# A change to a kernel

A Trainium2 kernel in raw Bass. Each change is traced through the code before it is run; then its result is given, and at the end why.

## The inputs

From the reference program:

~~~python
D_MODEL = 1024
BATCH = 1
SEQ = 256
DEPTH = 2
HEAD_DIM = 64
POOL_WIDTH = D_MODEL // 4
POOL_WINDOWS = (2, 4, 8, 16)
N_POOL_GROUPS = len(POOL_WINDOWS)
POOL_GC = POOL_WIDTH // N_POOL_GROUPS
ATTN_WIDTH = D_MODEL - POOL_WIDTH
N_ATTN_HEADS = ATTN_WIDTH // HEAD_DIM
DIL_PATTERNS = ((128, 1), (512, 4), (2048, 16))
HEADS_PER_PATTERN = N_ATTN_HEADS // len(DIL_PATTERNS)
ROT_DIM = HEAD_DIM // 4
ROPE_THETA = 500000.0
BLK = 128
D_FF = 4 * D_MODEL
PLE_DIM = 256
EPS = 1e-6
DEPTH_2 = 1
GRID_W = 64
CTX_LEN = 256
DN_HEADS = 4
DN_DK = 128
DN_DV = 128
DN_KEY = DN_HEADS * DN_DK
DN_VAL = DN_HEADS * DN_DV
DN_CONV = 3
CHUNK = 64
SC_WIDTH = 512
SC_CONV = 3
FN_GROUPS = 4
FN_GROUP_DIM = 128
FN_WIDTH = FN_GROUPS * FN_GROUP_DIM
N_BRANCH = 3
D_FF_2 = ((8 * D_MODEL // 3 + 255) // 256) * 256
IN_SIZES = (2 * DN_KEY + DN_VAL, DN_VAL, 4 * DN_HEADS, 3 * SC_WIDTH, FN_WIDTH)
N_IN = 2 * DN_KEY + DN_VAL + DN_VAL + 4 * DN_HEADS + 3 * SC_WIDTH + FN_WIDTH
def setup_inputs(seed=0):
    out = dict(first_inputs(seed))
    for name, value in second_inputs(seed + 1).items():
        if name != "x":
            out[name + "_2"] = value
    return out
def setup_inputs(seed=0):
    import zlib
    import numpy as np
    out = dict(_drawn_inputs(seed))
    spreads = {}
    factors = {'norm1': 4.89,
     'pool_scale': 5.317,
     'norm3': 200.0,
     'ctx_2': 34.408,
     'c_ctx_2': 52.512,
     'norm1_g_2': 6.743,
     'dn_onorm_g_2': 178.795,
     'b_gate_2': 8.0,
     'norm2_g_2': 64.0,
     'final_g_2': 28.112,
     'norm2': 7.203,
     'dn_a_log_2': 3.393,
     'dn_dt_bias_2': 3.375,
     'w_fn_out_2': 3.956}
    for name, (base, spread) in spreads.items():
        noise = np.random.default_rng([zlib.crc32(name.encode()), seed]).standard_normal(out[name].shape)
        drawn = base * np.exp(spread * noise) if base else spread * noise
        out[name] = jnp.asarray(drawn.astype(out[name].dtype))
    for name, factor in factors.items():
        out[name] = (out[name] * factor).astype(out[name].dtype)
    return out
~~~

## The kernel

This version passes the check below. Parts that the changes do not touch are left out, as marked.

~~~python
from contextlib import ExitStack
import numpy as np
import concourse.bass as bass
from concourse import mybir
F32 = mybir.dt.float32
F32R = mybir.dt.float32r
I32 = mybir.dt.int32
ALU = mybir.AluOpType
ACT = mybir.ActivationFunctionType
AX = mybir.AxisListType
P = 128
T = 256
TT = T // P
D = 1024
KT = D // P
# ... lines 16 to 39 left out
MOD_PAIRS = 6 * D // 512
MOD_CHUNKS = 2 * MOD_PAIRS
# ... lines 42 to 44 left out
LATE_MODS = 8
# ... lines 46 to 101 left out
    put("sib", sib.reshape(P, -1))
    tt = np.arange(TT)[None, :, None] * P + np.arange(P)[:, None, None]
    ang = TWO_PI * ((tt * t[None, None, :]) % T) / T
    put("dft_cos", (np.cos(ang) / np.sqrt(T)).reshape(P, -1))
    put("dft_nsin", (-np.sin(ang) / np.sqrt(T)).reshape(P, -1))
    ang = TWO_PI * ((p * f) % P) / P
    put("dft_ch", np.concatenate([np.cos(ang), np.sin(ang)], 1) / np.sqrt(P))
    return a.astype(np.float32)
LAYER_VECS = (("norm1", KT), ("norm2", KT), ("norm3", KT), ("pool_scale", 2))
LV = sum(n for _, n in LAYER_VECS)
TILE_A = (("final_norm", KT), ("norm1_g_2", KT), ("norm2_g_2", KT), ("final_g_2", KT),
          ("b_gate_2", 24), ("c_2", KT), ("c_ctx_2", KT))
TILE_B = (("b_mod_2", 48), ("dn_conv_w_2", 36), ("sc_conv_w_2", 12), ("dn_onorm_g_2", 1))
def vec_columns():
    out, at = {}, DEPTH * LV
    for name, n in TILE_A:
        out[name] = at
        at += n
    rows_a = at
    for name, n in TILE_B:
        out[name] = at
        at += n
    return out, rows_a, at
Q2, K2, V2, Z2, BA2, SB2, SC2, SX2, FN2 = 0, 512, 1024, 1536, 2048, 2064, 2576, 3088, 3600
FILL = {"ctx": dict(ba=1, norm=2, tok=1, T0=1, T1=1, T2=1, T3=1, P=1, x0=1, u1=1, u3=1, s0=1,
                    **{f"{w}{lv}": 1 for w in "zxt" for lv in range(1, LEVELS)}),
# ... lines 128 to 137 stand in the diff
                vb=4, kd=4, uw=4, vnew=2, state=4)
class Banks:
    def __init__(self, full, free):
        self.full, self.free = full, free
        self.uses, self.fulls = {}, {}
        self.n_use = [0] * 8
        self.n_full = [0] * 8
    def claim(self, pe, name, bank):
        assert name not in self.uses, name
        if self.n_use[bank] > 0:
            pe.wait_ge(self.free[bank], self.n_use[bank])
        self.uses[name] = bank
        self.fulls[name] = self.n_full[bank] + 1
        self.n_use[bank] += 1
        return bank
    def filled(self, mm, bank):
        self.n_full[bank] += 1
        mm.then_inc(self.full[bank], 1)
    def bank(self, name):
        return self.uses[name]
    def wait_full(self, eng, name, nth=0):
        eng.wait_ge(self.full[self.uses[name]], self.fulls[name] + nth)
        return self.uses[name]
def ring(order):
    n = [0]
    def take():
        n[0] += 1
        return order[(n[0] - 1) % len(order)]
    return take
def filler(part, step, between=None):
    left = dict(FILL[part])
    def fill(point, most=None):
        for entry in LAT_EXTRA.get(point, []) if between else []:
            between(*entry)
        n = left.get(point, 0)
        n = n if most is None else min(n, most)
        left[point] = left.get(point, 0) - n
        for _ in range(n):
            step()
    return fill
def heads(b):
    return [HPG * g + 2 * b + i for g in range(3) for i in range(2)]
HEADS = [HPG * g + 2 * b + i for g, b in ((0, 0), (1, 0), (0, 1), (1, 1), (2, 0), (2, 1)) for i in range(2)]
CTX_LAYER = 1
def attention_order(layer):
    pairs = [(b, g) for b in range(2) for g in range(3)]
    def T(*numbers):
        return [("T", HPG * g + 2 * b + i) for b, g in (pairs[n] for n in numbers) for i in range(2)]
    def V(*numbers):
        return [("V", 2 * g + b) for b, g in (pairs[n] for n in numbers)]
    pool = [("pool", 0)]
    if layer != CTX_LAYER:
        return T(0, 1) + V(0) + T(2) + V(1) + T(3) + V(2) + pool + T(4) + V(3) + T(5) + V(4, 5)
    ctx, conv = ([[(kind, c)] for c in range(4)] for kind in ("ctx", "conv"))
    return ([("ba", 0)] + ctx[0] + T(0, 1) + conv[0] + ctx[1] + V(0, 1) + T(2, 3) + conv[1] + ctx[2] + V(2) + pool +
            V(3) + T(4, 5) + conv[2] + ctx[3] + V(4, 5) + conv[3])
# ... lines 194 to 203 stand in the diff
CAT_ORDER = [2 + x if k == "V" else 0 for k, x in ATT[0] if k in ("V", "pool")]
def up_at(j):
    return 14 + j if j < 2 else 13 + 2 * j
def down_at(j):
    return 16 + 2 * j if j < UPS - 1 else 45
KIND = {up_at(j): ("up", j) for j in range(UPS)} | {down_at(j): ("down", j) for j in range(UPS)}
class Stream:
    def __init__(self):
        self.chunks, self.at, self.split, self.direct = [], {}, {}, {}
    def add(self, name, src, n=CH, direct=False):
        self.at[name] = len(self.chunks)
        kind = self.direct if direct else self.split
        kind[name] = len(kind)
        self.chunks.append((name, src, n))
    def slot(self, name):
        return self.at[name] % RAW
    def loads(self, name):
        return 16 * (self.at[name] // RAW + 1)
    def piece(self, name, half):
        return (2 * self.split[name] + half) % PIECES
    def pieces(self, name, half=0):
        return 2 * self.split[name] + half + 1
    def width(self, name):
        return self.chunks[self.at[name]][2] // 2
def group_of(d, step):
    return 2 * d + (step if d == 0 else 1 - step)
def two_blocks(nc, a, out):
    K, NK = const_columns()
    V, ROWS_A, NV = vec_columns()
    with ExitStack() as ctx:
# ... lines 234 to 236 left out
        def S(name):
            if name not in sems:
                sems[name] = ctx.enter_context(nc.semaphore(name))
            return sems[name]
# ... lines 241 to 255 left out
        modc = sb("mod_cols", [P, 48, 2])
# ... lines 257 to 268 left out
        all_hi, all_lo = ([x[:, k, :] for k in range(KT)] for x in (xhi, xlo))
        in_hi = [yhi[:, k, :] for k in range(4)] + all_hi[4:]
        in_lo = [ylo[:, k, :] for k in range(4)] + all_lo[4:]
# ... lines 272 to 291 left out
        A = Arena()
# ... lines 293 to 298 left out
        z_n = A(4, T)
# ... lines 300 to 304 left out
        scr = [A(512) for _ in range(3)]
# ... lines 306 to 320 left out
        mod_src = [a["w_mod_2"][0][512 * r:512 * (r + 1), 512 * m:512 * (m + 1)].rearrange("(k p) n -> p k n", p=P)
                   for m in range(MOD_PAIRS) for r in range(2)]
# ... lines 323 to 348 left out
        for j in range(FF2 // 256):
            ffn += [k_all(a["w_ffn_in_2"][0], 256 * j), k_all(a["w_ffn_in_2"][0], FF2 + 256 * j)]
            if j:
                ffn += [k_rows(a["w_ffn_out_2"][0], 256 * (j - 1))]
        ffn += [k_rows(a["w_ffn_out_2"][0], FF2 - 256)]
        post_src += ffn
        st = Stream()
        def add_direct(entries):
            for kind, x in entries:
                if kind in ("mod", "ctx"):
                    st.add((kind, x), (mod_src if kind == "mod" else ctx_src)[x], direct=True)
        def layer_stream(layer):
            src = layer_src(layer)
            direct = [e for e in ATT[layer] if e[0] == "ctx"]
            early = 3
            for s in range(LAYER_CHUNKS):
                if s == 10:
                    add_direct(direct[:early])
                if s == 11:
                    add_direct(direct[early:])
                st.add((layer, s), src[s], CH // 2 if s in (46, 47) else CH)
                if (layer, s) == (1, 0):
                    add_direct(mod(12, 13))
                add_direct(FFN_EXTRA[layer].get(s - 1, []))
        for layer in range(DEPTH):
# ... lines 374 to 380 stand in the diff
            if s < LAYER_CHUNKS:
                return layer, s
            return (layer + 1, s - LAYER_CHUNKS) if layer + 1 < DEPTH else ("post", s - LAYER_CHUNKS)
        def split_hi(act, name, halves=(0, 1)):
            n = st.width(name)
            for half in halves:
                slot = st.piece(name, half)
                if name == (0, 0) and half == 0:
                    act.wait_ge(S("first_half"), 16)
                elif name == (0, 0) or half == 0:
                    act.wait_ge(landed[st.slot(name)], st.loads(name))
                v = st.pieces(name, half) - PIECES
                if v > 0:
                    act.wait_ge(pieces_done, v)
                nc.scalar.activation(whi[:, slot, 0:n], raw[:, st.slot(name), n * half:n * (half + 1)],
                                     ACT.Copy).then_inc(hi_ready, 1)
        def split_lo(dve, name, halves=(0, 1)):
            n = st.width(name)
            for half in halves:
                slot = st.piece(name, half)
                dve.wait_ge(hi_ready, st.pieces(name, half))
                nc.vector.tensor_tensor(wlo[:, slot, 0:n], raw[:, st.slot(name), n * half:n * (half + 1)],
                                        whi[:, slot, 0:n].bitcast(F32), ALU.subtract).then_inc(lo_ready, 1)
        def ln_exp_tables():
            nc.scalar.preload_act_table_set("natural_log_exp_and_others")
        def three(pe, o, ahi, alo, bhi, blo, start, stop=False):
# ... lines 407 to 411 left out
        def project(pe, name, out_tile, kts, act_hi, act_lo, wait_act=None, first=True, last=True):
            n = st.width(name)
            kp = max(kts // 2, 1)
            ms = n // kp // P
            for half in range(2):
                slot = st.piece(name, half)
                pe.wait_ge(lo_ready, st.pieces(name, half))
                for m in range(ms):
                    bank, c = out_tile(m)
                    o = ps[bank][:, c:c + T]
                    for k in range(kp):
                        f = half * kp + k
                        if wait_act and m == 0:
                            wait_act(f)
                        at = k * ms * P + m * P
                        mm = three(pe, o, whi[:, slot, at:at + P], wlo[:, slot, at:at + P],
                                   act_hi[f], act_lo[f],
                                   start=first and half == 0 and k == 0 and c == 0,
                                   stop=last and half == 1 and k == kp - 1)
                mm.then_inc(pieces_done, 1)
# ... lines 432 to 485 left out
        class Delta:
            def __init__(self, small, sil, ktok, vtok, g_a, g_x, g_t, scr, g_kb, rs):
# ... lines 488 to 498 left out
                self.ktok, self.vtok, self.A, self.X, self.T, self.scr, self.rs = ktok, vtok, g_a, g_x, g_t, scr, rs
# ... lines 500 to 556 left out
        def pe_ba_turned(pe, part, rows, take):
            pe.wait_ge(S("ba_rows"), 2 if part == "lat" else 1)
            b = banks.claim(pe, f"{part}_ba", take())
# ... lines 560 to 566 left out
        def pe_lat_inputs(pe, take, columns):
            for i, (name, c) in enumerate(lat_tiles):
                if i == 2:
                    columns()
                if i == len(lat_tiles) - 1:
                    ba_rows_sum(banks.claim(pe, "lat_ba_rows", take()),
                                [(k, x[:, k, :].bitcast(F32)) for k in range(KT) for x in (xhi, xlo)])
                b = banks.claim(pe, f"lat_{name}{c}", take())
                project(pe, ("post", i), lambda m: (b, T * m), KT, all_hi, all_lo,
                        (lambda f: pe.wait_ge(S("mt_act"), f + 1)) if i == 0 else None)
            pe_ba_turned(pe, "lat", scr[2], take)
        def pe_delta(pe, part, d_, take, fill):
            lat = part == "lat"
            told = lambda name, n: (S("dn_" + name), n + (CTX_TOLD[name] if lat else 0))
            C = lambda use: banks.claim(pe, f"{part}_{use}", take())
            F = banks.filled
            q_n, k_n, v_n, scr, z_sm = d_.q, d_.k, d_.v, d_.scr, d_.z_sm
            g_A, g_X, g_T = d_.A, d_.X, d_.T
            fill("ba")
            for i in range(4 if lat else 2):
                pe.wait_ge(*told("sq", i + 1))
                b = C(f"l2{i}")
                F(nc.tensor.matmul(ps[b][:, :], ones, scr[i % 2], start=True, stop=True), b)
# ... lines 590 to 630 left out
            for n in range(TT):
                pe.wait_ge(*told("P", n + 1))
                b = C(f"x0{n}")
# ... lines 634 to 636 left out
            fill("x0")
# ... lines 638 to 721 left out
        def act_lat_inputs(act, copy_rows):
            split_hi(act, ("post", 1))
            copy_rows()
            for i, (name, c) in enumerate(lat_tiles):
                b = banks.bank(f"lat_{name}{c}")
                act.wait_ge(pieces_done, st.pieces(("post", i), 1))
                tile = conv_names[name] + 2 * c
                if i == len(lat_tiles) - 1:
                    act_ba_rows(act, "lat", scr[2])
                conv_middle(D_LAT.sil, b, tile).then_inc(S("conv1"), 1)
                if i < len(lat_tiles) - 1:
                    split_hi(act, ("post", i + 2))
# ... lines 734 to 737 left out
        def act_delta(act, part, d_, fill, settle=None):
# ... lines 739 to 743 left out
            ktok, vtok, scr, rs = d_.ktok, d_.vtok, d_.scr, d_.rs
# ... lines 745 to 781 left out
            for i, g in enumerate(BY_CHUNK):
# ... lines 783 to 786 left out
                el = scr[1 + i % 2]
# ... lines 788 to 796 left out
            fill("x0")
# ... lines 798 to 836 left out
        def dve_lat_inputs(dve, sum_columns):
            for i, (name, c) in enumerate(lat_tiles):
                split_lo(dve, ("post", i + 1))
# ... lines 840 to 845 left out
        def dve_delta(dve, part, d_, fill):
# ... lines 847 to 851 left out
            sil, scr, rs, z_sm = d_.sil, d_.scr, d_.rs, d_.z_sm
# ... lines 853 to 874 left out
            for i in range(nq):
# ... lines 876 to 878 left out
                nc.vector.tensor_tensor(scr[i % 2].rearrange("p (m t) -> p m t", m=2), v, v, ALU.mult).then_inc(
# ... lines 880 to 907 left out
            def key_products(i, g):
# ... lines 909 to 911 left out
                for hh in range(DN_H):
                    one = slice(P * hh, P * (hh + 1))
                    ins = nc.vector.scalar_tensor_tensor(g_A[:, g, one], ps[b][:, one], beta_of(g)[:, hh:hh + 1],
                                                         scr[1 + i % 2][:, one], ALU.mult, ALU.mult)
# ... lines 916 to 928 left out
            for i, g in enumerate(BY_CHUNK):
# ... lines 930 to 933 left out
                free(nc.vector.tensor_tensor(h4(scr[0]), h4(ps[b][:, :]), per_head(gcol[:, g, :]), ALU.subtract), b)
                dve.drain()
                nc.vector.tensor_tensor(h4(scr[1 + i % 2]), h4(scr[0]), all_heads(col(f"lo{d}", 0, P)), ALU.max).then_inc(
                    S("dn_dl"), 1)
                if lat:
                    nc.vector.tensor_tensor(h4(g_dec[:, g, :]), h4(scr[0]), all_heads(col(f"up{d}", 0, P)),
# ... lines 940 to 955 left out
            for n in range(TT):
                b = W(f"x0{n}")
# ... lines 958 to 961 left out
            fill("x0")
# ... lines 963 to 1021 left out
        def pool_delta(pool, part, d_):
# ... lines 1023 to 1048 left out
            for g in range(4):
                d, n = chunk_of(g)
                pool.wait_ge(S("lat_egrow"), BY_CHUNK.index(g) + 1)
# ... lines 1052 to 1079 left out
        mx, sm, nb, dm, ex, wl, fac = (stat[:, i, :].rearrange("p (g b i q) -> p g b i q", g=3, b=2, i=2)
                                       for i in range(7))
        top = stat[:, 7, 0:8].rearrange("p (b n) -> p b n", b=2)
        tot = stat[:, 7, 8:16].rearrange("p (b n) -> p b n", b=2)
        rtot = stat[:, 7, 16:24].rearrange("p (b n) -> p b n", b=2)
        PADW = 16
        win = [L(2, PADW + T) for _ in range(5)]
        win_end = L.at
        p_tok = L(TT, 256)
        red = L(T)
        tok_at = L.at
        relu = [L(2, T) for _ in range(2)]
        relu2 = [L(2, T) for _ in range(2)]
        in_tok = Arena(tok_at)(TT, D)
        wide_at = L.at
        sq = L(KT, T)
        hc = Arena(wide_at)(KT, T)
        rows_ab = L(T)
        update = relu + relu2
        down_rows = [x.rearrange("p m t -> p (m t)") for x in update]
        inv_ms = rstd_b[:, T:T + 4]
        tok_sq = prob.rearrange("p a b -> p (a b)")[:, 0:D]
        tok_rstd = rstd_b[:, 0:TT]
        early = Arena(after_tables)
        pos_i = early(T)[0:1, :].bitcast(I32)
        pos_f = early(T)[0:1, :]
# ... lines 1106 to 1112 stand in the diff
        assert A.at <= turned_at
        c_sil = Arena(turned_at)(12, T)
        A = Arena(after_tables)
        c_vtok, c_kb, c_a, c_x, c_t = A(TT, DN_H, P), A(2, 512), A(4, 512), A(4, 512), A(4, 512)
        assert turned_at + 12 * T <= after_tables and A.at <= win_end
        D_CTX = Delta(c_small, c_sil, c_ktok, c_vtok, c_a, c_x, c_t, c_scr, c_kb, c_rs)
        D_LAT = Delta(small, sil, ktok, vtok, g_A, g_X, g_T, scr, Arena(DELTA_END)(2, 512), rstd_b[:, :])
        first_tables = K["mask"][0]
        rows_16 = (NV - P) // 16 * 16
        pool_w = sb("pool_blocks", [P, 2, P])
        two_k = lambda g, i: g.rearrange("p a b -> p (a b)")[:, 1024 * i:1024 * (i + 1)].rearrange(
            "p (k t) -> p k t", k=4)
        sc_y = two_k(g_X, 1)
        h_sq = g_A.rearrange("p a b -> p (a b)").rearrange("p (k t) -> p k t", k=KT)
        fn_ch = g_dec.rearrange("p a b -> p (a b)").rearrange("p (t g n) -> p t g n", t=2, g=4)
        gate = g_q.rearrange("p a b -> p (a b)").rearrange("p (k t) -> p k t", k=KT)
        merged = pre_x
        y_rows = g_A.rearrange("p a b -> p (a b)").rearrange("p (t d) -> p t d", t=2)
        mt = g_T.rearrange("p a b -> p (a b)").rearrange("p (k t) -> p k t", k=KT)
        ffo_rows = [g_T[:, i, :] for i in range(4)]
        ff_s = [scr[0].rearrange("p (m t) -> p m t", m=2), scr[1].rearrange("p (m t) -> p m t", m=2)]
        ff_p = [D_LAT.kb[:, i, :].rearrange("p (m t) -> p m t", m=2) for i in range(2)]
        @block.tensor
        def _(pe):
            full = banks.filled
# ... lines 1138 to 1144 stand in the diff
            def mod_chunk(i, take):
                j, r = i // 2, i % 2
                if r == 0:
                    banks.claim(pe, f"mod{j}", take())
                b = banks.bank(f"mod{j}")
                name = ("mod", i)
                if i == 0:
                    pe.wait_ge(S("small_tables"), 1)
                pe.wait_ge(landed[st.slot(name)], st.loads(name))
                for k in range(4):
                    mm = nc.tensor.matmul(ps[b][32 * k:32 * (k + 1), :], mod_cond[:, 4 * r + k, :],
                                          raw[:, st.slot(name), 512 * k:512 * (k + 1)], start=r == 0, stop=r == 1,
                                          skip_group_check=True)
                mm.then_inc(direct_done, 1)
            def features_first(pair_names, src, arrived):
                for c in range(4):
                    arrived(c)
                    b = pair_names(c)
                    for i in range(2):
                        for t in range(TT):
                            at = P * (2 * c + i)
                            mm = tr(ps[b][:, T * i + P * t:T * i + P * (t + 1)], src[:, t, at:at + P])
                    full(mm, b)
            take = ring(range(8))
            pe.wait_ge(S("consts"), 16)
            pe.wait_ge(S("pos_ready"), 1)
            b = banks.claim(pe, "rows", take())
# ... lines 1172 to 1174 left out
            b = banks.claim(pe, "vec", take())
# ... lines 1176 to 1178 left out
            features_first(lambda c: banks.claim(pe, f"x{c}", take()), in_tok,
                           lambda c: pe.wait_ge(S(f"x_landed{c // 2}"), 16) if c % 2 == 0 else None)
            for layer in range(DEPTH):
# ... lines 1182 to 1203 left out
                def first_input(f):
                    if layer and f == 4:
                        mod_chunk(12, low)
                        mod_chunk(13, low)
                    wait("n1_act", f + 1, KT)
                for s in range(6):
                    b = C(f"qk{s}")
                    project(pe, (layer, s), lambda m: (b, T * m), KT, in_hi, in_lo, first_input if s == 0 else None)
# ... lines 1212 to 1218 left out
                    elif s == 1:
                        ssq("ssq1", 1, CL("ssq1"))
                        if layer:
                            mod_columns(6)
# ... lines 1223 to 1228 left out
                project(pe, (layer, 6), lambda m: (b, T * m), KT, in_hi, in_lo)
# ... lines 1230 to 1239 left out
                for kind, x in ATT[layer]:
                    if kind == "T":
                        i = T_ORDER.index(x)
# ... lines 1243 to 1248 left out
                    elif kind == "V":
                        n = V_ORDER.index(x)
# ... lines 1251 to 1253 left out
                        for i in range(2):
                            hd = 2 * x + i
                            pt = probT[:, T_ORDER.index(hd) % 4, :]
# ... lines 1257 to 1276 left out
                if layer == CTX_LAYER:
                    pe_ba_turned(pe, "ctx", D_CTX.scr[2], low)
                def cat_ready(f):
                    first = max(f, 1)
                    wait("cat_act", 1 + max(CAT_ORDER.index(x) for x in [0] + list(range(2, first + 1))), 7)
                todo = list(range(10, 46))
                def step():
                    s = todo.pop(0)
                    kind, j = KIND.get(s, ("out", s - 10))
                    if kind == "out":
                        b = C(f"out{j}")
                        project(pe, (layer, s), lambda m: (b, T * m), KT, all_hi, all_lo,
                                cat_ready if j == 0 else None)
                    elif kind == "up":
                        b = C(f"up{j}")
                        project(pe, (layer, s), lambda m: (b, T * m), KT, all_hi, all_lo,
# ... lines 1293 to 1302 left out
                    for kind, x in FFN_EXTRA[layer].get(s, []):
                        if kind == "mod":
                            mod_chunk(x, high)
                        elif kind == "modc":
                            mod_columns(x)
# ... lines 1308 to 1312 left out
                for c in range(2):
                    for i in range(2):
                        banks.claim(pe, (layer, f"ple{2 * c + i}"), 4 + 2 * c + i)
                    project(pe, (layer, 46 + c), lambda m: (4 + 2 * c + m // 2, T * (m % 2)), 2, tiles(phi, 0, 2), tiles(plo, 0, 2))
# ... lines 1317 to 1320 left out
                for c in range(4):
# ... lines 1322 to 1324 left out
                    project(pe, (layer, 48 + c), lambda m: (b, T * m), KT, all_hi, all_lo,
                            (lambda f: wait("n3_act", f + 1, KT)) if c == 0 else None)
            take = ring(range(8))
            C = lambda use: banks.claim(pe, use, take())
# ... lines 1329 to 1345 left out
            def lat_fill():
# ... lines 1347 to 1349 left out
                project(pe, ("post", n_tiles + i), lambda m: (b, T * m), KT, all_hi, all_lo)
            def lat_mod(kind, x):
                if kind == "mod":
                    mod_chunk(x, take)
                elif kind == "modc":
                    mod_columns(x)
            mod_chunk(14, take)
            mod_chunk(15, take)
            pe_lat_inputs(pe, take, lambda: mod_columns(7))
            pe_delta(pe, "lat", D_LAT, take, filler("lat", lat_fill, lat_mod))
# ... lines 1360 to 1363 left out
                    b = C(f"fch{g}{t}")
                    full(nc.tensor.matmul(ps[b][:, 0:T], fn_u[g // 2][:, g % 2, P * t:P * (t + 1)], col("dft_ch", 0, T),
                                          start=True, stop=True), b)
            for i in range(2):
                pe.wait_ge(S("o_sq"), i + 1)
                b = C(f"onorm{i}")
                full(nc.tensor.matmul(ps[b][:, :], ones, scr[i], start=True, stop=True), b)
            for c in range(2):
                pe.wait_ge(S("fn_ch"), 4 * (c + 1))
                b = C(f"fpos{c}")
                for i in range(2):
                    for t in range(TT):
                        o = ps[b][:, T * i:T * (i + 1)]
                        nc.tensor.matmul(o, fn_ch[:, t, 2 * c + i, 0:P], col("dft_cos", T * t, T),
                                         start=t == 0, stop=False, skip_group_check=True)
                        mm = nc.tensor.matmul(o, fn_ch[:, t, 2 * c + i, P:2 * P], col("dft_nsin", T * t, T),
                                              start=False, stop=t == TT - 1, skip_group_check=True)
                full(mm, b)
            for n in range(3):
                for c in range(4):
                    b = C(f"gate{n}{c}")
                    project(pe, ("post", l), lambda m: (b, T * m), KT, all_hi, all_lo)
                    l += 1
                pe.wait_ge(S("branch_act"), 2 * (n + 1))
                for i in range(2):
# ... lines 1389 to 1400 stand in the diff
                    for b in range(4):
                        banks.claim(pe, f"ffo{b}", b)
                pe.wait_ge(S("ff_act"), j + 1)
                project_rows(pe, ("post", l), 0, tiles(yhi, 2 * (j % 2), 2), tiles(ylo, 2 * (j % 2), 2),
                             j == 0, j == nff - 1, S("ffo_half"))
            high = ring([4, 5, 6, 7])
            for j in range(nff):
                for x in "ab":
# ... lines 1409 to 1414 stand in the diff
                    l += 1
            ffn_out(nff - 1, l)
            for c in range(2):
                pe.wait_ge(S("ffo_act"), c + 1)
                pe.wait_ge(S("ffo_dve"), c + 1)
                for i in range(2):
                    turn_rows(pe, f"h5{2 * c + i}", 2 * c + i, ffo_rows, 2 * c + i)
            sum_tiles(banks.claim(pe, "final2", 4), pre_x, "sq_tiles", 8, 2)
            for half in range(2):
                for t in range(TT):
                    c = 2 * half + t
                    pe.wait_ge(S("y_cols"), 4 * (half + 1))
                    b = C(f"y_out{c}")
                    for k in range(4):
                        mm = tr(ps[b][:, P * k:P * (k + 1)], h[:, 4 * half + k, P * t:P * (t + 1)])
                    full(mm, b)
        @block.scalar
        def _(act):
            full = lambda use: banks.wait_full(act, use)
            free = lambda ins, b: ins.then_inc(banks.free[b], 1)
            def mod_copy(j):
                act.wait_ge(direct_done, st.direct["mod", 2 * j + 1] + 1)
                nc.scalar.activation(rows_of(j), ps[banks.bank(f"mod{j}")][:, :], ACT.Copy).then_inc(S("mod_copied"), 1)
            def rms(b, n, scale, out, power=-0.5, bias=eps_col):
                free(nc.scalar.activation(out, ps[b][:, 0:n], ACT.Ln, scale=scale, bias=bias), b)
# ... lines 1440 to 1469 left out
            for layer in range(DEPTH):
# ... lines 1471 to 1474 left out
                def norm_hi(name, at, ready, tiles=range(KT), to=all_hi):
# ... lines 1476 to 1507 left out
                if layer:
                    mod_copy(6)
# ... lines 1510 to 1534 left out
                if layer == CTX_LAYER:
                    for c in range(2):
# ... lines 1537 to 1540 left out
                        for m in range(2):
                            k = 2 * c + m
                            ins = nc.scalar.activation(hc[:, k, :], ps[b][:, T * m:T * (m + 1)], ACT.Identity,
                                                       scale=gains[:, 1, k:k + 1], bias=modc[:, k, 1:2])
# ... lines 1545 to 1582 left out
                for kind, x in ATT[layer]:
                    if kind == "T":
                        i = T_ORDER.index(x)
# ... lines 1586 to 1600 left out
                    elif kind == "ba":
                        act_ba_rows(act, "ctx", D_CTX.scr[2])
# ... lines 1603 to 1613 left out
                def step():
# ... lines 1615 to 1641 left out
                    for kind, x in FFN_EXTRA[layer].get(s, []):
                        if kind == "modr":
                            mod_copy(x)
# ... lines 1645 to 1687 left out
            done = lambda l: act.wait_ge(pieces_done, st.pieces(("post", l), 1))
            nxt = lambda l: split_hi(act, ("post", l + 1)) if ("post", l + 1) in st.split else None
            rms(W("norm1"), T, 1.0 / D, rstd[:, :], bias=col("eps2")).then_inc(S("post_rstd"), 1)
            for k in range(KT):
                act.wait_ge(S("mt"), k + 1)
                nc.scalar.activation(xhi[:, k, :], mt[:, k, :], ACT.Identity,
                                     bias=modc[:, k, 0:1]).then_inc(S("mt_hi"), 1)
# ... lines 1695 to 1708 left out
            def lat_copy(i):
# ... lines 1710 to 1722 left out
                else:
                    free(nc.scalar.activation(z_n[:, two, :], pair(b), ACT.Copy), b)
            def lat_mod(kind, x):
                if kind == "modr":
                    mod_copy(x)
# ... lines 1728 to 1731 left out
            act_lat_inputs(act, lambda: mod_copy(7))
# ... lines 1733 to 1748 left out
            nc.scalar.activation(z_n, z_n, ACT.Silu).then_inc(S("lat_z"), 1)
# ... lines 1750 to 1753 left out
                for c in range(4):
                    nxt(l)
                    done(l)
                    b = bank(f"gate{n}{c}")
                    if n and c == 0:
                        act.wait_ge(S("y_merged"), 4 * n)
                    for m in range(2):
                        ins = nc.scalar.activation(gate[:, 2 * c + m, :], ps[b][:, T * m:T * (m + 1)], ACT.Sigmoid,
                                                   bias=vcol("b_gate_2", KT * br + 2 * c + m))
                    if n == 2 and c == 3:
                        ln_exp_tables()
                    free(ins, b)
                    act.drain().then_inc(S("gate_sig"), 1)
                    if n and c == 0:
                        src = (sc_y, o_n)[n - 1]
                        act.wait_ge(S("sc_done") if n == 1 else S("o_done"), 1)
                        for i in range(2):
                            nc.scalar.activation(yhi[:, 2 * i:2 * i + 2, :], src[:, 2 * i:2 * i + 2, :],
                                                 ACT.Copy).then_inc(S("branch_hi"), 1)
                    l += 1
                for i in range(2):
                    nxt(l)
                    l += 1
            for k in range(KT):
                act.wait_ge(S("y_merged"), 8 + k // 2 + 1)
# ... lines 1779 to 1784 stand in the diff
            for k in range(KT):
# ... lines 1786 to 1791 stand in the diff
                b = bank(f"ffa{j}")
                if j >= 2:
                    act.wait_ge(S("ff_p"), j - 1)
                free(nc.scalar.activation(ff_s[j % 2], pair(b), ACT.Silu), b)
                act.drain().then_inc(S("ff_s"), 1)
                if j == FF2 // 256 - 1:
                    ln_exp_tables()
                l += 1
                nxt(l)
                act.wait_ge(S("ff_p"), j + 1)
                nc.scalar.activation(yhi[:, 2 * (j % 2):2 * (j % 2) + 2, :], ff_p[j % 2], ACT.Copy).then_inc(
                    S("ff_hi"), 1)
                l += 1
                if j:
                    nxt(l)
                    l += 1
            nxt(l)
            for n in range(2):
                if n == 0:
                    act.wait_ge(S("ffo_half"), 1)
                else:
                    done(l)
                free(nc.scalar.activation(ffo_rows[2 * n], ps[2 * n][:, :], ACT.Copy), 2 * n)
                act.drain().then_inc(S("ffo_act"), 1)
            for c in range(4):
# ... lines 1817 to 1825 left out
        def _(dve):
# ... lines 1827 to 1863 left out
            def mod_sum(j):
                b = full(f"mod{j}")
                bm = vec[:, V["b_mod_2"] + 4 * j:V["b_mod_2"] + 4 * j + 4].unsqueeze(2).broadcast_to([P, 4, 2])
                parts = ps[b][:, :].rearrange("p (m k j) -> p m j k", m=4, k=4)[:, :, 0:2, :]
                free(v.tensor_reduce(modc[:, 4 * j:4 * j + 4, :], parts, AX.X, ALU.add), b)
                dve.drain()
                v.tensor_tensor(modc[:, 4 * j:4 * j + 4, :], modc[:, 4 * j:4 * j + 4, :], bm, ALU.add)
                if j == 3:
                    dve.drain()
                    gain_of(0, "norm1_g_2", 8, 0)
                    gain_of(1, "norm1_g_2", 8, 1)
                    dve.drain().then_inc(S("mod_early"), 1)
                if j == 9:
                    dve.drain()
                    gain_of(2, "norm2_g_2", 32, 0)
                if j == 3:
                    fn = vec[:, V["final_norm"]:V["final_norm"] + KT]
                    v.tensor_tensor(final_g[:, 0, :], fn, gains[:, 0, :], ALU.mult)
                    v.tensor_tensor(final_g[:, 1, :], fn, fn, ALU.mult)
                    dve.drain()
                    v.tensor_scalar(final_g[:, 1, :], final_g[:, 1, :], EPS, None, ALU.add)
            def gain_of(i, norm, tile, j):
                n = V[norm]
                v.scalar_tensor_tensor(gains[:, i, :], modc[:, tile:tile + KT, j], 1.0, vec[:, n:n + KT], ALU.add, ALU.mult)
# ... lines 1888 to 1903 left out
            for layer in range(DEPTH):
# ... lines 1905 to 1909 left out
                def norm_lo(name, at, tiles=range(KT), hi=all_hi, lo=all_lo, before=0):
# ... lines 1911 to 1932 left out
                if layer:
                    mod_sum(6)
# ... lines 1935 to 2012 left out
                if layer == CTX_LAYER:
                    for c in range(2, 4):
                        b = W(f"ctx{c}")
                        for m in range(2):
                            j = 2 * c + m
                            ins = v.tensor_scalar(hc[:, j, :], ps[b][:, T * m:T * (m + 1)], gains[:, 1, j:j + 1],
                                                  modc[:, j, 1:2], ALU.mult, ALU.add)
# ... lines 2020 to 2061 left out
                def step():
# ... lines 2063 to 2088 left out
                    for kind, x in FFN_EXTRA[layer].get(s, []):
                        if kind == "modc":
                            mod_sum(x)
# ... lines 2092 to 2145 left out
            done = lambda l: dve.wait_ge(pieces_done, st.pieces(("post", l), 1))
            nxt = lambda l: split_lo(dve, ("post", l + 1)) if ("post", l + 1) in st.split else None
            dve.wait_ge(S("post_rstd"), 1)
            modulated(h, lambda k: final_g[:, 0, k:k + 1], lambda k: modc[:, k, 0:1], ("mt", "mt_hi"), "mt_act")
# ... lines 2150 to 2171 left out
            def lat_mod(kind, x):
                if kind == "modc":
                    mod_sum(x)
            dve_lat_inputs(dve, lambda: mod_sum(7))
# ... lines 2176 to 2197 left out
            v.scalar_tensor_tensor(o_n, o_n, vcol("dn_onorm_g_2"), z_n, ALU.mult, ALU.mult).then_inc(S("o_done"), 1)
# ... lines 2199 to 2205 left out
            def merged_lo(c):
                for k in (2 * c, 2 * c + 1):
                    dve.wait_ge(S("merged_hi"), k + 1)
                    v.tensor_tensor(xlo[:, k, :], merged[:, k, :], xhi[:, k, :].bitcast(F32), ALU.subtract).then_inc(
                        S("merged_act"), 1)
            for n in range(3):
                for c in range(4):
                    nxt(l)
                    if n and c == 0:
                        src = (sc_y, o_n)[n - 1]
                        for i in range(2):
                            dve.wait_ge(S("branch_hi"), 2 * n + i + 1)
                            s2 = slice(2 * i, 2 * i + 2)
                            v.tensor_tensor(ylo[:, s2, :], src[:, s2, :], yhi[:, s2, :].bitcast(F32),
                                            ALU.subtract).then_inc(S("branch_act"), 1)
                    l += 1
                for i in range(2):
                    nxt(l)
                    done(l)
                    dve.wait_ge(S("gate_sig"), 4 * (n + 1))
                    for c in (2 * i, 2 * i + 1):
                        b = bank(f"y{n}{c}")
                        s2 = slice(2 * c, 2 * c + 2)
                        if n == 0:
                            free(v.tensor_tensor(merged[:, s2, :], pair(b), gate[:, s2, :], ALU.mult), b)
                        else:
                            free(v.tensor_tensor(ff_s[c % 2], pair(b), gate[:, s2, :], ALU.mult), b)
# ... lines 2233 to 2241 stand in the diff
                    k = 2 * c + m
                    ins = v.scalar_tensor_tensor(h[:, k, :], ps[b][:, T * m:T * (m + 1)], modc[:, tile + k, 0:1],
                                                 h[:, k, :], ALU.mult, ALU.add)
                free(ins, b)
                dve.drain().then_inc(S("h_res"), 1)
            for c in range(4):
# ... lines 2248 to 2253 stand in the diff
            for j in range(FF2 // 256):
# ... lines 2255 to 2260 stand in the diff
                if j >= 2:
                    dve.drain()
                free(v.tensor_tensor(ff_p[j % 2], ff_s[j % 2], pair(b), ALU.mult), b)
                dve.drain().then_inc(S("ff_p"), 1)
                dve.wait_ge(S("ff_hi"), j + 1)
                y2 = slice(2 * (j % 2), 2 * (j % 2) + 2)
                v.tensor_tensor(ylo[:, y2, :], ff_p[j % 2], yhi[:, y2, :].bitcast(F32), ALU.subtract).then_inc(
                    S("ff_act"), 1)
                l += 1
                if j:
                    nxt(l)
                    l += 1
            for n in range(2):
                if n == 0:
                    dve.wait_ge(S("ffo_half"), 1)
                else:
                    done(l)
                free(v.tensor_copy(ffo_rows[2 * n + 1], ps[2 * n + 1][:, :]), 2 * n + 1)
                dve.drain().then_inc(S("ffo_dve"), 1)
            for c in range(4):
                residual(W(f"h5{c}"), c, 40)
            dve.wait_ge(S("post_rstd"), 4)
            for k in range(KT):
                v.scalar_tensor_tensor(h[:, k, :], h[:, k, :], vcol("final_g_2", k), rstd[:, :], ALU.mult,
                                       ALU.mult).then_inc(S("y_cols"), 1)
# ... lines 2286 to 2396 left out
~~~

## The check

Each version is built for the chip and then run in the instruction-level simulator with its race detector on. The run must end, and the outputs must be finite and agree with the reference within bounds. A version can fail by a data race, a semaphore race, a deadlock, NaN or inf, wrong values, a read of memory that it has not written, or a refusal by the build. The simulator fills memory that was never written with NaN and refuses most reads of bytes that still belong to an earlier tile.

## Change 1, to the kernel above

~~~diff
--- before.py
+++ after.py
@@ -128,10 +128,12 @@
         "lat": dict(ba=2, norm=4, T0=1, T1=1, T2=1, T3=1, end=1)}
 BY_CHUNK = (0, 2, 1, 3)
 LAT_FILL = ["z0", "z1"] + [f"sc{c}" for c in range(6)] + ["fn0", "fn1"]
-LAT_EXTRA = {"P": [("mod", 16)], "x0": [("mod", 17), ("modr", 8)], "z1": [("modc", 8)],
-             "z2": [("mod", 18)], "x2": [("mod", 19), ("modr", 9)], "t2": [("modc", 9)],
-             "z3": [("mod", 20)], "x3": [("mod", 21), ("modr", 10)], "t3": [("modc", 10)],
-             "z4": [("mod", 22)], "x4": [("mod", 23), ("modr", 11)], "t4": [("modc", 11)]}
+LAT_EXTRA = {"P": [("mod", 8)], "x0": [("mod", 9), ("modr", 4)], "z1": [("modc", 4)],
+             "z2": [("mod", 10)], "x2": [("mod", 11), ("modr", 5)], "t2": [("modc", 5)],
+             "z3": [("mod", 16)], "x3": [("mod", 17), ("modr", 8)], "t3": [("modc", 8)],
+             "z4": [("mod", 18)], "x4": [("mod", 19), ("modr", 9)], "t4": [("modc", 9)]}
+MOD_ORDER = (0, 1, 2, 3, 6, 7, 4, 5, 8, 9, 10, 11)
+W_O_AT = 34
 LAST_FILL = 6 + len(LAT_FILL)
 CTX_TOLD = dict(ba=1, ba2=1, sq=2, kn=2, rs=2, g=1, gcol=1, ecol=1, bcol=1, tok=1, tg=4,
                 dl=4, el=4, A=4, P=2, T=2, XI=2, X=2 * LEVELS, Z=2 * (LEVELS - 1), N=2 * (LEVELS - 1), T2=2 * (LEVELS - 2),
@@ -194,10 +196,10 @@
 def mod(*chunks):
     return [("mod", i) for i in chunks]
 FFN_EXTRA = ({}, {})
-for j in range(LATE_MODS - 2):
+for j in range(4):
     for at, entry in ((0, ("mod", 2 * j)), (1, ("mod", 2 * j + 1)), (1, ("modr", j)), (2, ("modc", j))):
         FFN_EXTRA[0].setdefault(15 + 3 * j + at, []).append(entry)
-LAT_MODS = mod(*range(2 * LATE_MODS, 2 * MOD_PAIRS))
+LAT_MODS = mod(8, 9, 10, 11, 16, 17, 18, 19)
 ATT = [attention_order(layer) for layer in range(DEPTH)]
 T_ORDER = [x for k, x in ATT[0] if k == "T"]
 V_ORDER = [x for k, x in ATT[0] if k == "V"]
@@ -374,7 +376,11 @@
             layer_stream(layer)
         add_direct(mod(14, 15))
         for l, src in enumerate(post_src):
+            if l == W_O_AT + 4:
+                add_direct(mod(22, 23))
             st.add(("post", l), src)
+            if l == W_O_AT:
+                add_direct(mod(20, 21))
             if l == LAST_FILL:
                 add_direct(LAT_MODS)
         def chunk(layer, s):
@@ -1106,7 +1112,9 @@
         dn_row = early(16)[0:1, :]
         mod_rows = [Arena(turned_at)(4, 512)[:, i, :] for i in range(4)]
         def rows_of(j):
-            return mod_rows[j % 4] if j < LATE_MODS - 1 else scr[j % 2]
+            if j >= 10:
+                return z_n[:, 2 * (j % 2):2 * (j % 2) + 2, :].rearrange("p k t -> p (k t)")
+            return mod_rows[j % 4] if j in (0, 1, 2, 3, 6) else scr[j % 2]
         A = Arena()
         c_small, c_scr, c_ktok = A(1280), [A(512) for _ in range(3)], A(TT, DN_H, P)
         c_rs = A(512)
@@ -1138,7 +1146,7 @@
             tr = lambda o, x: nc.tensor.transpose(o, x, ident)
             def mod_columns(j):
                 b = banks.bank(f"mod{j}")
-                pe.wait_ge(S("mod_copied"), j + 1)
+                pe.wait_ge(S("mod_copied"), MOD_ORDER.index(j) + 1)
                 for i in range(4):
                     mm = tr(ps[b][:, P * i:P * (i + 1)], rows_of(j)[:, P * i:P * (i + 1)])
                 full(mm, b)
@@ -1389,12 +1397,20 @@
                     y0, y1 = C(f"y{n}{2 * i}"), C(f"y{n}{2 * i + 1}")
                     project(pe, ("post", l), lambda m: ((y0, y1)[m // 2], T * (m % 2)), 4, tiles(yhi, 0, 4), tiles(ylo, 0, 4))
                     l += 1
+            def merged_input(f):
+                if f == 4:
+                    mod_chunk(20, take)
+                    mod_chunk(21, take)
+                pe.wait_ge(S("merged_act"), f + 1)
             for c in range(4):
                 b = C(f"wo{c}")
-                project(pe, ("post", l), lambda m: (b, T * m), KT, all_hi, all_lo,
-                        (lambda f: pe.wait_ge(S("merged_act"), f + 1)) if c == 0 else None)
+                project(pe, ("post", l), lambda m: (b, T * m), KT, all_hi, all_lo, merged_input if c == 0 else None)
+                if c == 1:
+                    mod_columns(10)
                 l += 1
             sum_tiles(C("norm2"), pre_x, "sq_tiles", 4, 2)
+            mod_chunk(22, lambda: 3)
+            mod_chunk(23, lambda: 3)
             nff = FF2 // 256
             def ffn_out(j, l):
                 if j == 0:
@@ -1409,6 +1425,8 @@
                     b = banks.claim(pe, f"ff{x}{j}", high())
                     project(pe, ("post", l), lambda m: (b, T * m), KT, all_hi, all_lo,
                             (lambda f: pe.wait_ge(S("mt_act"), KT + f + 1)) if j == 0 and x == "a" else None)
+                    if j == 0 and x == "a":
+                        mod_columns(11)
                     l += 1
                 if j:
                     ffn_out(j - 1, l)
@@ -1779,6 +1797,8 @@
                 nc.scalar.activation(xhi[:, k, :], merged[:, k, :], ACT.Copy).then_inc(S("merged_hi"), 1)
             for c in range(4):
                 nxt(l)
+                if c == 0:
+                    mod_copy(10)
                 square_pair(c, c + 1)
                 l += 1
             rms(W("norm2"), T, 1.0 / D, rstd[:, :]).then_inc(S("post_rstd"), 1)
@@ -1786,6 +1806,7 @@
                 act.wait_ge(S("mt"), KT + k + 1)
                 nc.scalar.activation(xhi[:, k, :], mt[:, k, :], ACT.Identity,
                                      bias=modc[:, 24 + k, 0:1]).then_inc(S("mt_hi"), 1)
+            mod_copy(11)
             for j in range(FF2 // 256):
                 nxt(l)
                 done(l)
@@ -2233,9 +2254,11 @@
                             dve.drain()
                             v.tensor_tensor(merged[:, s2, :], merged[:, s2, :], ff_s[c % 2], ALU.add)
                         dve.drain().then_inc(S("y_merged"), 1)
-                        if n == 2 and c:
-                            merged_lo(c - 1)
+                        if n == 2 and c == 1:
+                            merged_lo(0)
+                            merged_lo(1)
                     l += 1
+            merged_lo(2)
             merged_lo(3)
             def residual(b, c, tile):
                 for m in range(2):
@@ -2248,6 +2271,8 @@
                 nxt(l)
                 done(l)
                 residual(bank(f"wo{c}"), c, 16)
+                if c == 1:
+                    mod_sum(10)
                 l += 1
             dve.wait_ge(S("post_rstd"), 3)
             modulated(h, lambda k: gains[:, 2, k:k + 1], lambda k: modc[:, 24 + k, 0:1], ("mt", "mt_hi"), "mt_act", KT)
@@ -2255,6 +2280,8 @@
                 nxt(l)
                 l += 1
                 nxt(l)
+                if j == 0:
+                    mod_sum(11)
                 done(l)
                 dve.wait_ge(S("ff_s"), j + 1)
                 b = bank(f"ffb{j}")
~~~

### Trace

1. Hunks in order.
 - `LAT_EXTRA`: renumbers the four modulation pairs run inside the delta part from 8, 9, 10, 11 to 4, 5, 8, 9. Adds `MOD_ORDER` and `W_O_AT = 34`.
 - `FFN_EXTRA`: layer 0 runs pairs 0 to 3 instead of 0 to 5. `LAT_MODS` becomes chunks 8–11 and 16–19.
 - Stream: chunks 20, 21 go after post 34; chunks 22, 23 go before post 38.
 - `rows_of`: pairs 10, 11 use halves of `z_n`; 0, 1, 2, 3, 6 use `mod_rows`; the rest use `scr[j % 2]`.
 - `mod_columns`: the wait count comes from `MOD_ORDER`.
 - PE: 20, 21 inside wo0, columns 10 after wo1, 22, 23 into bank 3 after norm2, columns 11 after ffa0.
 - ACT: `mod_copy(10)` at wo c=0, `mod_copy(11)` before the FFN loop.
 - DVE: `merged_lo` calls move; `mod_sum(10)` and `mod_sum(11)` are added.

2. Does `mod_copied` count the right copy? ACT copies 0, 1, 2, 3 in layer 0, 6 at layer 1's start, 7 in `act_lat_inputs`, 4, 5, 8, 9 at x0, x2, x3, x4, then 10 and 11. That is `MOD_ORDER` exactly. Pair 4 waits for 7, pair 9 for 10, pair 10 for 11, pair 11 for 12. One engine makes all the increments in order, so each value has one meaning.

3. Does stream order match PE order for `direct_done`? PE consumes 0–7, 12, 13, the ctx chunks, 14, 15, then P:8, x0:9, z2:10, x2:11, z3:16, x3:17, z4:18, x4:19, then 20–23. `LAT_MODS` lists 8, 9, 10, 11, 16, 17, 18, 19. `st.direct` numbers by add order, so `st.direct["mod", 2 * j + 1] + 1` names the right matmul.

4. Is 34 the index of wo0? `LAST_FILL = 6 + len(LAT_FILL)` is 16, with six input tiles (0–5) and ten fills (6–15). Gates and outputs take 3 × (4 + 2) = 18, so wo runs at 34–37 and ffa0 is 38. The stream reads 34, m20, m21, 35, 36, 37, m22, m23, 38. PE reads 20 and 21 during 34, and 22 and 23 before 38. The positions agree.

5. Can the loads deadlock? In wo0, `merged_input` at f=4 runs after the `lo_ready` wait for 34's second half, so 34 has left `raw`; m20 and m21 need only earlier slots. For m22 and m23, ACT at c=3 runs `nxt(37)`, which waits for 38 to land, while PE reaches `mod_chunk(22, ...)` only after norm2, which needs ACT's later squares. With RAW of 3 or more, 38 reuses the slot of 37 or an earlier chunk, so no cycle forms; with RAW of 2 it would reuse m22's slot and lock. The value of `RAW` is left out, so the printed lines do not close this fully, and no printed line shows a ring of two.

6. The `scr` rows: the new sequence at x0, x2, x3, x4 is 4, 5, 8, 9, giving scr 0, 1, 0, 1; the old 8, 9, 10, 11 gave the same buffers at the same points. The reuse of scr[0] by pair 8 is ordered directly: `mod_copy(8)` waits for chunk 17, which PE issues after `mod_columns(4)` at z1, and the TensorE page of the Trainium skill states that matmuls start and complete in program order. Pair 6 takes `mod_rows[2]` after pair 2 on the same ground.

7. Is `z_n` free when pair 10 is copied there? Its last printed reader is DVE's `v.scalar_tensor_tensor(o_n, o_n, ..., z_n, ...).then_inc(S("o_done"), 1)`. ACT executes `act.wait_ge(S("o_done") ...)` at n=2, c=0, before the wo loop. The shape is [128, 2, 256] flattened to 512, matching the PSUM source. Pairs 10 and 11 use separate halves, and every one of the 512 columns is written before PE transposes it behind `mod_copied`. The aliases printed for this phase use g_A, g_X, g_T, g_q, g_dec, pre_x, scr and `D_LAT.kb`, not `z_n`.

8. Values and the order of sums. Pairs cover four tiles each: residual wo uses 16–23 (pairs 4, 5, summed in the delta part), the bias 24–31 uses 6 and 7, gain 2 uses 32–39 (8 then 9, so `if j == 9: dve.drain(); gain_of(2...)` still sees both), and the last residual uses 40–47 (10, 11). After `mod_sum(10)` the next residual ends in a drain; after `mod_sum(11)` the `dve.drain().then_inc(S("ff_p"), 1)` follows. The `h5` residual is later than both. Pair 3 still makes gains 0 and 1 in layer 0.

9. PE around wo. Claims: wo0, mod10, wo1, wo2, wo3, norm2 fall on banks last held by gate20–23, y20, y21, eight claims earlier. Those are freed by ACT and DVE without later PE work. mod10 has its own bank, so its start flag cannot clear wo0's bits in the middle of the group: the PSUM page limits the clear to that bank. ACT copies 10 after `nxt(34)`; PE then transposes after wo1; DVE sums after residual wo1. No circular wait appears.

10. Bank 3 for mod11: `claim` waits for `free[3]` to reach its previous uses. Any earlier owner in the ring, whether wo, mod10, norm2 or y, is freed by DVE or by ACT's `rms`. FFN tiles use banks 4–7. `ffo3` is claimed at j=1 through `ffn_out(0, l)` and waits for `mod_sum(11)`, which DVE runs in j=0. That sum needs columns 11 after ffa0, which need `mod_copy(11)`, which needs chunks 22 and 23, issued before ffa0. DVE's preceding `nxt(39)` needs ACT to split 40, after ffa0 only. The chain ends.

11. `merged_lo(1)` at c=1 waits for `merged_hi` 4, which needs `y_merged` 10. The drain just before the call raises it to 10. ACT must first finish `nxt(33)`; chunk 33 was already split by DVE at `nxt(32)`, and PE's y22 and y23 do not depend on this wait. Tiles 4–7 are handled after the loop, in order, so `merged_act` keeps its meaning. The overwrite of `xlo` follows `gate_sig` 12, when all gate projections have been read out. `square_pair` overwriting `merged` cannot be ordered from its left-out body.

12. Does `mod_cond` still live at wo and FFN time? Its allocation is left out. `vec` and `ident` are used to the end by `vcol("final_g_2", k)` and `turn_rows`. For `mod_cond` no printed line writes over it after the delta part; this stays a residual risk.

13. Weighing. No certain fault follows from the printed lines. Residual risks are `RAW` in step 5 and the unseen placement of `mod_cond`. The riskiest new access is the copy of pair 10 into `z_n`, closed by ACT's wait on `o_done`. The forecast is that the run ends with matching values.

Verdict before the run: it passes the check (chance of passing: 83 in 100).

### Result

The version passed the check. It also gave the right result on a Trainium2 chip.

## Why change 1 passed

A near version deadlocked:

~~~text
DeadlockException: Deadlock detected!
simulate(): machine quiescent with 9 timeline(s) still parked — deadlock:
  Core 0: ACT waits for PE, PE waits for ACT.
  Core 0: ACT is stuck at I-11556 (Activation, kernel.py:1816): pieces_done (Sem106) is 284 and must be >= 286. PE I-8220 (Matmult, kernel.py:415) would add 1, but comes 24 instructions after I-8193, where PE is stuck; 65 more instructions would add to it.
  Core 0: PE is stuck at I-8193 (EventSemaphore, just before kernel.py:413): bank_free4 (Sem120) is 57 and must be >= 58. ACT I-11556 (Activation, kernel.py:1816) would add 1, but ACT is stuck at it; 7 more instructions would add to it.
[cut]
~~~

From that version to this one:

~~~diff
--- before.py
+++ after.py
@@ -1410,6 +1410,6 @@
                 l += 1
             sum_tiles(C("norm2"), pre_x, "sq_tiles", 4, 2)
-            mod_chunk(22, take)
-            mod_chunk(23, take)
+            mod_chunk(22, lambda: 3)
+            mod_chunk(23, lambda: 3)
             nff = FF2 // 256
             def ffn_out(j, l):
~~~

The tight place is the bank of `mod11`. In this version `mod_chunk(22, lambda: 3)` puts it on bank 3. Its release is the `tensor_reduce` in `mod_sum(11)`. That needs `mod_columns(11)`, which PE issues only after ffa0's projection. Nothing PE must claim before that point uses bank 3: `high = ring([4, 5, 6, 7])` gives ffa0 bank 4, and `ffo3` is claimed on bank 3 only at j=1.

The near version passed `take`. PE parked with `bank_free4` at 57, needing 58, just before a matmul. ACT parked at the Silu, with `pieces_done` at 284, needing 286: the two halves of one chunk, so ffa0's. PE was therefore at ffa0's claim of bank 4: a later ffa tile on that bank would need only a Silu that ACT had already passed. The ring's last eight claims before ffa0 are y23, wo0, `mod10`, wo1, wo2, wo3, norm2 and `mod11`. ACT at the Silu is past its `mt` waits, which come after the release of the first seven, so only `mod11` can still hold bank 4; this also puts norm2 on bank 3. The message names neither tile. It offers ACT's Silu as the next increment, but that one releases ffa0 itself; the missing one is DVE's.

The rule comes from the code: a claim waits for the bank's earlier releases, so no release may depend on PE work queued behind that claim. The result gives a pass in the simulator and, separately, a right result on a chip.

The trace in hindsight. Step 10 decided it: "FFN tiles use banks 4–7", `ffo3` waits at j=1, and `mod_sum(11)` needs columns 11 after ffa0. The near run breaks exactly that chain. Recounts hold: `MOD_ORDER` waits 7, 10, 11 and 12; wo0 at 16 + 18 = 34; `merged_hi` 4 needing `y_merged` 10; `gate_sig` 12. Step 13 ranked the `z_n` copy as riskiest, while the near run broke at `mod11`'s bank, which step 10 had closed. Steps 5 and 12 rested on left-out lines (`RAW`, `mod_cond`), and step 11 left `square_pair` open; the pass settles these for this build. The lock at a `RAW` of 2 is not run.

To carry over. When a change adds a PSUM tile whose release needs PE work queued after a later claim, list every claim PE makes in between and check that none takes the same bank, above all where one bank ring hands over to another.
